# A change to a kernel

A Trainium2 kernel in raw Bass. Each change is traced through the code before it is run; then its result is given, and at the end why.

## The inputs

From the reference program:

~~~python
D_MODEL = 1024
BATCH = 1
SEQ = 512
DEPTH = 2
GRID_W = 64
CTX_LEN = 256
NORM_EPS = 1e-6
SSM_HEADS = 16
SSM_HEAD_DIM = 64
SSM_INNER = SSM_HEADS * SSM_HEAD_DIM
SSM_STATE = 128
SSM_GROUPS = 2
SSM_GN = SSM_GROUPS * SSM_STATE
SSM_XBC = SSM_INNER + 2 * SSM_GN
SSM_PROJ = SSM_INNER + SSM_XBC + 2 * SSM_HEADS
SSM_CONV_W = 5
SSD_CHUNK = 128
DT_MIN = 0.001
DT_MAX = 0.1
NA_HEADS = 16
NA_HEAD_DIM = 64
NA_INNER = NA_HEADS * NA_HEAD_DIM
NA_ROWS = 8
NA_COLS = 16
AB_PROJ = SSM_PROJ + 3 * NA_INNER
AB_OUT = SSM_INNER + NA_INNER
GQA_HEADS = 16
GQA_KV_HEADS = 4
GQA_HEAD_DIM = 64
GQA_Q = GQA_HEADS * GQA_HEAD_DIM
GQA_KV = GQA_KV_HEADS * GQA_HEAD_DIM
GQA_PROJ = GQA_Q + 2 * GQA_KV
Q_BLOCK = 128
ROPE_THETA = 10000.0
N_EXPERTS = 32
N_GROUPS = 8
EXPERTS_PER_GROUP = N_EXPERTS // N_GROUPS
TOP_K = 2
D_EXPERT = 512
MOE_BLOCK = 128
kernel_name = "hybrid_ssd_natten_gqa_moe_prefix_dit"
~~~

The reference program's inputs, by name, type and shape:

~~~text
x: float32 [1, 512, 1024]
c: float32 [1, 1024]
ctx: float32 [1, 256, 1024]
c_ctx: float32 [1024]
w_mod: float32 [2, 1024, 6144]
b_mod: float32 [2, 6144]
norm1_g: float32 [2, 1024]
norm2_g: float32 [2, 1024]
final_g: float32 [1024]
ab_w_in: float32 [1, 1024, 5664]
ab_w_out: float32 [1, 2048, 1024]
ssm_conv_w: float32 [1, 5, 1536]
ssm_conv_b: float32 [1, 1536]
ssm_A_log: float32 [1, 2, 16]
ssm_dt_bias: float32 [1, 2, 16]
ssm_D: float32 [1, 16]
ssm_norm_g: float32 [1, 1024]
na_rpb: float32 [1, 16, 15, 31]
gqa_w_in: float32 [1, 1024, 1536]
gqa_w_out: float32 [1, 1024, 1024]
gqa_q_norm: float32 [1, 64]
gqa_k_norm: float32 [1, 64]
router_w: float32 [1024, 32]
router_bias: float32 [32]
moe_w_gate: float32 [2, 32, 1024, 512]
moe_w_up: float32 [2, 32, 1024, 512]
moe_w_down: float32 [2, 32, 512, 1024]
~~~

## The kernel

This version passes the check below. Parts that the changes do not touch are left out, as marked.

~~~python
from contextlib import ExitStack, contextmanager
import concourse.bass as bass
from concourse import mybir
F32 = mybir.dt.float32
F32R = mybir.dt.float32r
BF16 = mybir.dt.bfloat16
I32 = mybir.dt.int32
ALU = mybir.AluOpType
ACT = mybir.ActivationFunctionType
AX = mybir.AxisListType
P = 128
D = 1024
KD = D // P
N_LAT, N_CTX = 512, 256
LT, CT = N_LAT // P, N_CTX // P
NT = LT + CT
TOK = N_LAT + N_CTX
EPS = 1e-6
HEADS, HD = 16, 64
XBC = 1536
O_Z, O_XBC, O_DT, O_Q, O_K, O_V = 0, 1024, 2560, 2592, 3616, 4640
GRID = 64
NEG = -1.0e30
NE, NG, EPG, DE = 32, 8, 4, 512
CAP = TOK
BLK = 128
MOD = 6 * D
C_IDENT, C_ONES, C_TRIF, C_TRIB, C_TRIS, C_NEGF, C_NEGB = [i * P for i in range(7)]
# ... lines 29 to 38 left out
CONV_W = N_LAT + 4 + N_CTX
RAW_W = CONV_W + 4
class Chain:
    def __init__(self, eng, sem):
        self.eng, self.sem, self.n = eng, sem, 0
    def __call__(self, ins):
        ins.then_inc(self.sem, 1)
        self.n += 1
        self.eng.wait_ge(self.sem, self.n)
class Kernel:
    def __init__(self, nc, ctx, io):
        self.nc, self.ctx, self.io = nc, ctx, io
        self.n_sems, self.stage_sems, self.old_sems = 0, [], []
        self.passed = nc.alloc_semaphore("loop_wait_passed")
        self.base = (nc.sbuf_base + 31) // 32 * 32
        self.at = 0
        def region(name, n):
            self.at += n
            return ctx.enter_context(nc.sbuf_tensor(name, [P, n], F32))[:, :]
# ... lines 58 to 63 stand in the diff
        self.r2, self.r3 = self.r23[:, 0:NT * D], self.r23[:, NT * D:]
        self.const = region("const", C_END)
        self.negb = region("negb", TOK)
        self.identb = region("identb", P // 2)
        self.misc_at = self.at
        self.misc = region("misc", MISC)
        self.ps = ctx.enter_context(nc.psum_tensor("ps", [P, 8, 512], F32))
# ... lines 71 to 74 left out
        self.xT = self.xt_r.rearrange("p (k t) -> p k t", k=KD)
        dram = nc.dram_tensor
        self.mods = dram("mods", (2, 2 * MOD), F32).ap()
        self.rpb_flat = dram("rpb_flat", (1, HEADS * 15 * 31 + 128), F32).ap()
        self.rows = dram("rows", (TOK, D), F32).ap()
        self.slots = dram("slots", (NE * CAP, 2), I32).ap()
        self.pairs = dram("pairs", (2 * TOK, D), F32).ap()
    def overlay(self, name, start, n, dtype=F32):
        return self.nc.alloc_sbuf_tensor_at(name, [P, n], dtype, offset=self.base + 4 * start)[:, :]
    def sem(self, name):
        self.n_sems += 1
        s = self.nc.alloc_semaphore(f"{name}_{self.n_sems}")
        self.stage_sems.append(s)
        return s
    @contextmanager
    def stage(self):
        if self.old_sems:
            self.nc.clear_and_free_semaphores(self.old_sems)
        self.old_sems, self.stage_sems = self.stage_sems, []
        with self.nc.Block() as block:
            yield block
# ... lines 96 to 98 left out
def load_stage(k):
    nc, io = k.nc, k.io
# ... lines 101 to 104 left out
    with k.stage() as block:
# ... lines 106 to 119 left out
        def _(dve):
            dve.memset(pad, 0.0).then_inc(zeroed, 1)
            dve.wait_ge(const_in, 16)
            dve.tensor_copy(k.identb.bitcast(BF16), k.ident)
            negb = k.negb.bitcast(BF16).rearrange("p (g t l) -> p g t l", g=2, t=NT)
            for g, col in enumerate((C_NEGF, C_NEGB)):
                for t in range(NT):
# ... lines 127 to 190 stand in the diff
    shifts = scratch[:, 2 * D:4 * D].rearrange("p (c d) -> p c d", c=2)
    g = scratch[:, 4 * D:5 * D] if mod else gains[:, 0, :]
    xn = scratch[:, 5 * D:7 * D].rearrange("p (s d) -> p s d", s=2)
    junk = scratch[:, 7 * D:8 * D]
    stat = k.misc[:, 0:3 * NT].rearrange("p (a t) -> p a t", a=3)
    dst = rows_out if rows_out is not None else out
    with k.stage() as block:
        @block.sync
        def _(sp):
            sp.dma_start(g, g_row.to_broadcast([P, D])).then_inc(g_in, 16)
            if mod:
                for cond in range(2):
                    sp.dma_start(gains[:, cond, :], k.mod_row(cond, mod[0], mod[1])).then_inc(mod_in, 16)
                    sp.dma_start(shifts[:, cond, :], k.mod_row(cond, mod[0], mod[2])).then_inc(mod_in, 16)
            if prefetch:
                prefetch(sp)
            if dst is not None:
                for i, t in enumerate(tiles):
                    sp.wait_ge(rows_ready, i + 1)
                    sp.dma_start(dst[t * P:(t + 1) * P, :], xn[:, i % 2, :]).then_inc(stored[i % 2], 16)
                for s in range(2):
                    sp.wait_ge(stored[s], 16 * (T // 2))
        @block.scalar
        def _(act):
            link = Chain(act, squared)
# ... lines 216 to 230 stand in the diff
                for cond in range(2):
                    dve.scalar_tensor_tensor(out=gains[:, cond, :], in0=gains[:, cond, :], scalar=1.0, in1=g,
                                             op0=ALU.add, op1=ALU.mult).then_inc(gain_ready, 1)
            dve.wait_ge(root, 1)
            dve.reciprocal(stat[:, 2, 0:T], stat[:, 1, 0:T]).then_inc(rooted, 1)
            dve.wait_ge(rooted, 1)
            if mod:
                dve.wait_ge(gain_ready, 2)
# ... lines 239 to 245 stand in the diff
                last = dve.scalar_tensor_tensor(out=xn[:, i % 2, :], in0=src(t), scalar=stat[:, 2, i:i + 1],
                                                in1=gains[:, cond, :], op0=ALU.mult, op1=ALU.mult)
                if mod:
# ... lines 249 to 340 stand in the diff
        at += n
        return rest[:, at - n:at]
    v["conv"] = part(2 * CONV_W).rearrange("p (s n) -> p s n", s=2)
# ... lines 344 to 364 left out
    for nm in ("dt", "adt", "nac", "eac", "etot", "wst", "u0", "u1"):
        v[nm] = small(NT * 32).rearrange("p (t n) -> p t n", t=NT)
# ... lines 367 to 381 stand in the diff
    par_in, par_T, par_ok = k.sem("conv_par_in"), k.sem("conv_par_T"), k.sem("conv_par_ready")
    bc_in, sel_in = k.sem("ssd_bc_in"), k.sem("sel_in")
    padded, conved, silued, chain = k.sem("pads_zeroed"), k.sem("conved"), k.sem("silued"), k.sem("conv_chain")
    turned, copied = k.sem("xs_turned"), k.sem("xs_copied")
# ... lines 386 to 389 left out
    raw, conv = v["raw"], v["conv"]
# ... lines 391 to 409 left out
        def _(pool):
            for c0 in (0, 2 + N_LAT, RAW_W - 2):
                pad = pool.memset(raw[:, :, c0:c0 + (4 if c0 == 2 + N_LAT else 2)], 0.0)
                pad.then_inc(padded, 1)
# ... lines 414 to 528 left out
    yprod, y_ok, chain = k.sem("ydiag_prod"), k.sem("ydiag_taken"), k.sem("ydiag_chain")
    raw = v["raw"]
# ... lines 531 to 590 left out
            def take(h):
                dve.wait_ge(yprod, h + 1)
                dve.scalar_tensor_tensor(out=y4[:, :, h, :], in0=xs4[:, :, h, :], scalar=v["bc"][:, 64 + h:65 + h],
                                         in1=k.ps[:, 4 + h % 2, 0:NT * HD].rearrange("p (t n) -> p t n", t=NT),
                                         op0=ALU.mult, op1=ALU.add).then_inc(y_ok, 1)
# ... lines 596 to 607 left out
def ssd_states_stage(k, v):
    nc = k.nc
    weighted, off_prod, st_prod = k.sem("x_weighted"), k.sem("yoff_prod"), k.sem("state_prod")
    state_ok, y_ok, chain = k.sem("state_ready"), k.sem("yoff_taken"), k.sem("state_chain")
    raw, S, xw, yo = v["raw"], v["state"], v["xw"], v["yo"]
    order = [[LT, LT + 1] + list(range(LT)), [LT + 1, LT] + list(range(LT))[::-1]]
# ... lines 614 to 622 left out
    with k.stage() as block:
# ... lines 624 to 641 left out
        def _(pool):
            for n, (i, d) in enumerate(steps):
                t = order[d][i]
                if i < NT - 1:
                    if i > 0:
                        pool.wait_ge(st_prod, n - 1)
                    pool.tensor_tensor(heads(xw[:, d, :]), heads(v["xs"][:, t, :]), per_head(v["wst"], t, d),
                                       ALU.mult).then_inc(weighted, 1)
        @block.vector
        def _(dve):
            link = Chain(dve, chain)
            for n, (i, d) in enumerate(steps):
# ... lines 654 to 658 left out
                if i < NT - 1:
                    dve.wait_ge(st_prod, n + 1)
                    if i == 0:
                        dve.tensor_copy(S[:, d, :], st_ps(d)).then_inc(state_ok, 1)
                    else:
# ... lines 664 to 677 stand in the diff
    with k.stage() as block:
        @block.vector
        def _(dve):
            for t in range(0, NT, 2):
                dve.tensor_tensor(v["y"][:, t, :], v["y"][:, t, :], z[:, t, :], ALU.mult)
        @block.gpsimd
# ... lines 684 to 706 stand in the diff
def attention_stage(k, name, qT, kT, vv, oT, n_ctx_units, bias, pt, pt_ctx):
# ... lines 708 to 712 left out
    pv_done, o_ok, chain = k.sem(f"{name}_pv"), k.sem(f"{name}_o_taken"), k.sem(f"{name}_chain")
# ... lines 714 to 716 left out
    bias_in = [k.sem(f"{name}_bias_in{s}") for s in range(2)]
    bias_ok = k.sem(f"{name}_bias_masked")
    groups = []
# ... lines 720 to 730 left out
    with k.stage() as block:
# ... lines 732 to 810 left out
        def _(dve):
# ... lines 812 to 840 left out
            def take(i):
                h, is_ctx, _ = groups[i]
                a, b = (N_LAT, N_LAT + N_CTX) if is_ctx else (0, N_LAT)
                r = (h % 2) * HD
                dve.wait_ge(pv_done, i + 1)
# ... lines 846 to 853 stand in the diff
                    maximum(n)
                if 1 <= n <= N:
                    normalise(n - 1)
# ... lines 857 to 876 stand in the diff
    load_gates.count = 16 * conds
    def evacuate(which, eng, j, ps, link):
        t, n = where[j]
# ... lines 880 to 886 stand in the diff
    logit, sig, chain = k.sem("logits"), k.sem("sigmoid"), k.sem("route_chain")
    mask_ok, ranked, dest_ok = k.sem("choice_mask"), k.sem("ranks"), k.sem("slots_known")
    fill_ok, filled, put, idx_in = k.sem("fill_made"), k.sem("table_filled"), k.sem("slots_put"), k.sem("slots_in")
    at = 0
    def part(*shape):
# ... lines 892 to 902 left out
    rw = part(KD, NE)
    rb = part(NE)
    s, sb, prod = part(T, NE), part(T, NE), part(T, NE)
# ... lines 906 to 910 left out
    M = part(T, NE)
# ... lines 912 to 922 left out
        def _(sp):
            sp.dma_start(rw, io["router_w"].rearrange("(k p) e -> p k e", p=P)).then_inc(rw_in, 16)
            sp.dma_start(rb, io["router_bias"].rearrange("(a e) -> a e", a=1).to_broadcast([P, NE])).then_inc(rb_in, 16)
            sp.wait_ge(fill_ok, 2)
            sp.dma_start(k.slots.rearrange("(p n) w -> p n w", p=P), fill).then_inc(filled, 16)
            sp.wait_ge(put, 2 * T * 16)
            sp.dma_start(r["idxs"], k.slots.rearrange("(e c) w -> c e w", c=CAP)[0:P]).then_inc(idx_in, 16)
            sp.wait_ge(idx_in, 16)
# ... lines 931 to 958 left out
        def _(act):
            act.wait_ge(logit, 1)
            act.activation(s, k.ps[:, 7, 0:T * NE].rearrange("p (t e) -> p t e", t=T), ACT.Sigmoid).then_inc(sig, 1)
# ... lines 962 to 1017 left out
    W = KD * DE
    raw = k.overlay("expert_raw", k.results_at, 3 * W)
    parts = k.overlay("expert_parts", k.big_at, 6 * W, F32R)
# ... lines 1021 to 1023 left out
    for i, (nm, kk) in enumerate((("wg", KD), ("wu", KD), ("wd", DE // P))):
# ... lines 1025 to 1034 left out
    r["xT"] = [[tiles(turned, (2 * s + j) * D, KD, P) for j in range(2)] for s in range(2)]
    hidden = k.overlay("expert_hidden_T", k.big_at + 6 * W + 2 * D, 2 * DE, F32R)
    r["hT"] = [tiles(hidden, j * DE, DE // P, P) for j in range(2)]
    plain = k.overlay("more_rows_T", k.big_at, D + 2 * DE)
    r["more_xT"], r["more_hT"], r["more_sg"] = tiles(plain, 0, KD, P), tiles(plain, D, DE // P, P), plain[:, D + DE:]
    r["w_in"] = {n: [k.nc.alloc_semaphore(f"{n}{p}_in_{k.n_sems}") for p in range(2)] for n in KINDS}
    r["gate"] = k.xt_r[:, 4 * D:6 * D].rearrange("p (c d) -> p c d", c=2)
    return r
KINDS = ("wg", "wu", "wd")
def load_piece(k, layer, r, eng, n, p, e):
    src = k.io[{"wg": "moe_w_gate", "wu": "moe_w_up", "wd": "moe_w_down"}[n]]
# ... lines 1046 to 1050 left out
def split_products(pe, out, stat, move, first=True, last=True):
    for i, (a, b) in enumerate(THREE):
        mm = pe.matmul(out, stat[a], move[b], start=(first and i == 0), stop=(last and i == 2))
    return mm
# ... lines 1055 to 1078 left out
    hi_ok = {n: k.sem(f"{n}_high") for n in KINDS}
    lo_ok = {n: k.sem(f"{n}_low") for n in KINDS}
    used = {n: k.sem(f"{n}_prod") for n in KINDS}
    x_in, y_out = k.sem("rows_in"), k.sem("pair_rows_out")
    x_turned, xhi_ok, xT_ok, silu_ok, hid_ok = (k.sem("rows_T"), k.sem("rows_T_high"), k.sem("rows_T_low"),
                                                k.sem("gate_silu"), k.sem("hidden"))
# ... lines 1085 to 1094 left out
        k.stage_sems += [s for n in KINDS for s in r["w_in"][n]]
# ... lines 1096 to 1181 left out
            def high(n, p, e):
                act.wait_ge(r["w_in"][n][p], 16 * (e + 1))
                wait_from(act, used[n], 2 * e - 1 + p)
                act.activation(piece(r[n + "_hi"], p), piece(r[n], p), ACT.Copy).then_inc(hi_ok[n], 1)
# ... lines 1186 to 1221 left out
            def low(n, p, e):
                dve.wait_ge(hi_ok[n], 2 * e + 1 + p)
                dve.tensor_tensor(piece(r[n + "_lo"], p), piece(r[n], p), piece(r[n + "_hi"], p).bitcast(F32),
                                  ALU.subtract).then_inc(lo_ok[n], 1)
            def low_rows_T(s, e):
                dve.wait_ge(xhi_ok, e + 1)
                dve.tensor_tensor(r["xT"][s][1], x_ps, r["xT"][s][0].bitcast(F32), ALU.subtract).then_inc(xT_ok, 1)
# ... lines 1229 to 1252 left out
    nc, io = k.nc, k.io
    w_in, idx_in, x_in, y_out = k.sem("more_w_in"), k.sem("more_idx_in"), k.sem("more_rows_in"), k.sem("more_pairs_out")
    gu_done, d_done, x_turned, xT_ok = k.sem("more_gu"), k.sem("more_down"), k.sem("more_rows_T"), k.sem("more_rows_T_copied")
    silu_ok, hid_ok, h_turned, hT_ok, y_ok = (k.sem("more_silu"), k.sem("more_hidden"), k.sem("more_hidden_T"),
                                              k.sem("more_hidden_T_copied"), k.sem("more_y"))
    J = T * P // BLK - 1
    wg, wu, wd, yo, hid, xb, idx = [r[n] for n in ("wg", "wu", "wd", "yo", "hid", "xb")] + [r["idx"][0]]
    xT, hT, sg = r["more_xT"], r["more_hT"], r["more_sg"]
# ... lines 1261 to 1278 left out
        def _(pool):
            more = pool.value_load(r["more"][0:1, 0:1], min_val=0, max_val=1)
            with pool.If(more > 0):
                for n in blocks(pool):
                    wait_alone(k, pool, idx_in, 16 * n)
                    gather_rows(k, pool, xb, idx).then_inc(x_in, 16)
                    wait_alone(k, pool, y_ok, n)
                    scatter_rows(k, pool, T, yo, idx).then_inc(y_out, 16)
                    wait_alone(k, pool, y_out, 16 * n)
# ... lines 1288 to 1331 left out
        def _(dve):
            more = dve.value_load(r["more"][0:1, 0:1], min_val=0, max_val=1)
            with dve.If(more > 0):
                for n in blocks(dve):
                    dve.wait_ge(silu_ok, n)
                    dve.tensor_tensor(hid, sg, k.ps[:, 1, :], ALU.mult).then_inc(hid_ok, 1)
                    dve.wait_ge(d_done, n)
                    dve.tensor_copy(yo, k.ps[:, 2:4, :].rearrange("p a n -> p (a n)")).then_inc(y_ok, 1)
def combine_stage(k, layer, T, r):
    nc = k.nc
    gate_in, chain, done = k.sem("moe_gate_in"), k.sem("combine_chain"), k.sem("combined")
# ... lines 1343 to 1345 left out
    with k.stage() as block:
        @block.sync
        def _(sp):
            for cond in range(conds):
                sp.dma_start(r["gate"][:, cond, :], k.mod_row(cond, layer, 5)).then_inc(gate_in, 16)
            for t in range(T):
                if t >= 2:
                    sp.wait_ge(done, t - 1)
                for c in range(2):
                    sp.dma_start(buf[:, t % 2, c, :], k.pairs[(c * T + t) * P:(c * T + t + 1) * P, :])\
                        .then_inc(y_in[t % 2], 16)
        @block.vector
        def _(dve):
            link = Chain(dve, chain)
            dve.wait_ge(gate_in, 16 * conds)
            for t in range(T):
# ... lines 1362 to 1366 left out
                link(dve.tensor_tensor(a, a, r["gate"][:, 0 if t < LT else 1, :], ALU.mult))
                dve.tensor_tensor(k.h[:, t, :], k.h[:, t, :], a, ALU.add).then_inc(done, 1)
def moe(k, layer, T, xT_scratch):
# ... lines 1370 to 1374 left out
    norm_stage(k, lambda t: k.h[:, t, :], range(T), k.io["norm2_g"][layer:layer + 1, :], (layer, 4, 3), k.xT,
               k.rw[:, 0:8 * D], rows_out=k.rows, prefetch=first_expert)
    router_stage(k, T, r)
# ... lines 1378 to 1391 stand in the diff
    KV = 4
    H2 = HD // 2
    g_in, tab, chain, sq, root = k.sem("qk_gain_in"), k.sem("rope_tables"), k.sem("rope_chain"), k.sem("qk_squared"), k.sem("qk_root")
    q_ok, k_ok, v_ok, turned, copied = k.sem("q_roped"), k.sem("k_roped"), k.sem("v_doubled"), k.sem("qk_T"), k.sem("qk_T_copied")
    q, kv = g["q"], g["kv"]
# ... lines 1397 to 1400 left out
    at = 128 + 8 * LT * H2
    sq_q = g["small"][:, at:at + LT * HEADS].rearrange("p (t h) -> p t h", t=LT)
    sq_k = g["small"][:, at + 64:at + 64 + NT * KV].rearrange("p (t h) -> p t h", t=NT)
    tmp = g["tmp"]
# ... lines 1405 to 1408 left out
    with k.stage() as block:
        @block.sync
        def _(sp):
            sp.dma_start(gains[:, 0, :], io["gqa_q_norm"].to_broadcast([P, HD])).then_inc(g_in, 16)
            sp.dma_start(gains[:, 1, :], io["gqa_k_norm"].to_broadcast([P, HD])).then_inc(g_in, 16)
# ... lines 1414 to 1432 left out
        def _(pool):
            vh = kv[:, :, KV * HD:2 * KV * HD].rearrange("p t (h n) -> p t h n", n=HD)
            for c in range(2):
                for t in range(NT):
                    op = pool.tensor_copy(g["vd"][:, t, :, c * HD:(c + 1) * HD], vh[:, t])
            op.then_inc(v_ok, 1)
# ... lines 1439 to 1476 left out
        def _(pe):
            for i in range(LT + NT):
                if i >= 2:
                    pe.wait_ge(copied, i - 1)
# ... lines 1481 to 1484 left out
                else:
                    t = i - NT
                    pe.wait_ge(q_ok, t + 1)
                    for c in range(KD):
                        tr = pe.transpose(k.ps[:, 2 * (i % 2) + c // 4, (c % 4) * P:(c % 4 + 1) * P],
# ... lines 1490 to 1510 stand in the diff
    pt_ctx = k.rw[:, 20224:20224 + 4 * N_CTX].rearrange("p (s k t) -> p s k t", s=2, k=CT)
    def rows_of(ap, h, a, b):
        r = (h % 2) * HD
# ... lines 1514 to 1544 stand in the diff
        load_stage(k)
        modulation_stage(k)
# ... lines 1547 to 1573 left out
    for col, f in ((C_COS, np.cos), (C_SIN, np.sin)):
# ... lines 1575 to 1583 left out
def kernel(**inputs):
# ... lines 1585 to 1589 left out
    arrays, io = {}, {}
    const, sel = shape_constants()
    for name, a in [(n, inputs[n]) for n in _INS] + [("const", const), ("sel", sel)]:
        a = _np.ascontiguousarray(a)
        arrays[f"in_{name}_dram"] = a
        io[name] = nc.dram_tensor(f"in_{name}_dram", a.shape, _mybir.dt.from_np(a.dtype), kind="ExternalInput").ap()
# ... lines 1596 to 1600 left out
~~~

## The check

Each version is built for the chip and then run in the instruction-level simulator with its race detector on. The run must end, and the outputs must be finite and agree with the reference within bounds. A version can fail by a data race, a semaphore race, a deadlock, NaN or inf, wrong values, a read of memory that it has not written, or a refusal by the build. The simulator fills memory that was never written with NaN and refuses most reads of bytes that still belong to an earlier tile.

## Change 1, to the kernel above

~~~diff
--- before.py
+++ after.py
@@ -58,6 +58,7 @@
         self.h = region("stream", NT * D).rearrange("p (t d) -> p t d", t=NT)
         self.big_at = self.at
         self.xt_r = region("xt", NT * D)
+        self.work_at = self.at
         self.rw = region("work", 21600)
         self.results_at = self.at
         self.r23 = region("results", 2 * NT * D)
@@ -127,64 +128,62 @@
                     dve.tensor_copy(negb[:, g, t, :], k.const[:, col:col + P])
 def modulation_stage(k):
     nc, io = k.nc, k.io
-    cond_in, cond_T, cond_ready = k.sem("cond_in"), k.sem("cond_T"), k.sem("cond_ready")
-    bias_in, prod_done, added, stored = k.sem("bmod_in"), k.sem("mod_prod"), k.sem("mod_added"), k.sem("mods_out")
-    SLOTS, CH = 4, 512
-    w_in = [k.sem(f"wmod_in{s}") for s in range(SLOTS)]
-    n_chunks = 2 * MOD // CH
+    cond_in, cond_T, silu_ok, hi_ok = k.sem("cond_in"), k.sem("cond_T"), k.sem("cond_silu"), k.sem("cond_high")
+    CH = 512
     c_rows = k.misc[0:16, 0:P]
     c_cols = k.misc[:, P:P + 16]
-    wring = k.rw[:, 0:SLOTS * KD * CH].rearrange("p (s k n) -> p s k n", s=SLOTS, k=KD)
-    row = k.r23[0:2, :]
+    parts = k.overlay("cond_parts", k.misc_at + 2 * P, 32, F32R)
+    c_hi, c_lo = parts[:, 0:16], parts[:, 16:32]
     with k.stage() as block:
         @block.sync
         def _(sp):
             sp.dma_start(c_rows[0:8, :], io["c"].rearrange("a (k p) -> (a k) p", p=P)).then_inc(cond_in, 16)
             sp.dma_start(c_rows[8:16, :], io["c_ctx"].rearrange("(k p) -> k p", p=P)).then_inc(cond_in, 16)
-            for cond in range(2):
-                sp.dma_start(row[cond:cond + 1, :],
-                             io["b_mod"].rearrange("(a l) n -> a (l n)", a=1)).then_inc(bias_in, 16)
-            for j in range(n_chunks):
-                layer, c0 = divmod(j * CH, MOD)
-                if j >= SLOTS:
-                    sp.wait_ge(prod_done, j - SLOTS + 1)
-                sp.dma_start(wring[:, j % SLOTS],
-                             io["w_mod"][layer, :, c0:c0 + CH].rearrange("(k p) n -> p k n", p=P))\
-                    .then_inc(w_in[j % SLOTS], 16)
-            sp.wait_ge(added, n_chunks)
-            sp.dma_start(k.mods, row).then_inc(stored, 16)
-            sp.wait_ge(stored, 16)
-        @block.scalar
-        def _(act):
-            act.wait_ge(cond_T, 1)
-            act.activation(c_cols, k.ps[:, 7, 0:16], ACT.Silu).then_inc(cond_ready, 1)
         @block.tensor
         def _(pe):
             pe.wait_ge(cond_in, 32)
             pe.transpose(k.ps[:, 7, 0:16], c_rows, k.ident[0:16, 0:16]).then_inc(cond_T, 1)
-            pe.wait_ge(cond_ready, 1)
-            for j in range(n_chunks):
-                pe.wait_ge(w_in[j % SLOTS], 16 * (j // SLOTS + 1))
-                if j >= 4:
-                    pe.wait_ge(added, j - 3)
-                for kk in range(KD):
-                    mm = pe.matmul(k.ps[0:2, j % 4, :], c_cols[:, kk:16:8], wring[:, j % SLOTS, kk, :],
-                                   start=(kk == 0), stop=(kk == KD - 1))
-                mm.then_inc(prod_done, 1)
+        @block.scalar
+        def _(act):
+            act.wait_ge(cond_T, 1)
+            act.activation(c_cols, k.ps[:, 7, 0:16], ACT.Silu).then_inc(silu_ok, 1)
+            act.wait_ge(silu_ok, 1)
+            act.activation(c_hi, c_cols, ACT.Copy).then_inc(hi_ok, 1)
         @block.vector
         def _(dve):
-            dve.wait_ge(bias_in, 32)
-            for j in range(n_chunks):
-                dve.wait_ge(prod_done, j + 1)
-                part = row[:, j * CH:(j + 1) * CH]
-                dve.tensor_tensor(part, k.ps[0:2, j % 4, :], part, ALU.add).then_inc(added, 1)
-def norm_stage(k, src, tiles, g_row, mod, xT, scratch, rows_out=None, out=None, prefetch=None):
+            dve.wait_ge(hi_ok, 1)
+            dve.tensor_tensor(c_lo, c_cols, c_hi.bitcast(F32), ALU.subtract)
+    row = k.r23[0:2, :]
+    stored = k.nc.alloc_semaphore("mods_out")
+    def load_bias(sp, sem):
+        for cond in range(2):
+            sp.dma_start(row[cond:cond + 1, :], io["b_mod"].rearrange("(a l) n -> a (l n)", a=1)).then_inc(sem, 16)
+    load_bias.count = 32
+    def operands(kk, w):
+        return (c_hi[:, kk:16:8], c_lo[:, kk:16:8]), w
+    groups = []
+    for j in range(2 * MOD // CH):
+        layer, c0 = divmod(j * CH, MOD)
+        groups.append((pieces_of(io["w_mod"][layer], c0, CH, 4), [([2, CH], operands, "v")]))
+    def store(sp):
+        sp.dma_start(k.mods, row).then_inc(stored, 16)
+        sp.wait_ge(stored, 16)
+    def evacuate(which, eng, j, ps, link):
+        part = row[:, j * CH:(j + 1) * CH]
+        return eng.tensor_tensor(part, ps, part, ALU.add)
+    product_stage(k, "mod", groups, rings(k, "mod", k.work_at, 4, k.work_at + 8192, 3), evacuate, load_bias, store)
+def norm_stage(k, src, tiles, g_row, mod, xT, scratch, rows_out=None, out=None, prefetch=None,
+               split=None):
     nc = k.nc
     T = len(tiles)
     g_in, mod_in = k.sem("gain_in"), k.sem("mod_in")
     squared, root, rooted = k.sem("squared"), k.sem("root"), k.sem("rstd")
     rows_ready, gain_ready, chain = k.sem("rows_ready"), k.sem("gain_ready"), k.sem("norm_chain")
     turned, copied = k.sem("turned"), k.sem("turned_copied")
+    hi_ok, lo_ok = k.sem("turned_high"), k.sem("turned_low")
+    turning = xT is not None or split is not None
+    def turned_ps(i):
+        return k.ps[:, 2 * (i % 2):2 * (i % 2) + 2, :].rearrange("p a (b c) -> p (a b) c", c=P)
     stored = [k.sem(f"rows_stored{s}") for s in range(2)]
     nr = 2 if mod else 1
     gains = scratch[:, 0:nr * D].rearrange("p (c d) -> p c d", c=nr)
@@ -216,15 +215,21 @@
             for i, t in enumerate(tiles):
                 link(act.activation(junk, src(t), ACT.Square, accum_out=stat[:, 0, i:i + 1]))
             act.activation(stat[:, 1, 0:T], stat[:, 0, 0:T], ACT.Sqrt, bias=k.eps, scale=1.0 / D).then_inc(root, 1)
-            if xT is not None:
+            if turning:
                 for i, t in enumerate(tiles):
                     act.wait_ge(turned, i + 1)
-                    act.activation(xT[:, :, t * P:(t + 1) * P],
-                                   k.ps[:, 2 * (i % 2):2 * (i % 2) + 2, :].rearrange("p a (b c) -> p (a b) c", c=P),
-                                   ACT.Copy).then_inc(copied, 1)
+                    if split:
+                        act.activation(split[0][:, :, t * P:(t + 1) * P], turned_ps(i), ACT.Copy).then_inc(hi_ok, 1)
+                    if xT is not None:
+                        act.activation(xT[:, :, t * P:(t + 1) * P], turned_ps(i), ACT.Copy).then_inc(copied, 1)
         @block.vector
         def _(dve):
             link = Chain(dve, chain)
+            def low(i):
+                t = tiles[i]
+                dve.wait_ge(hi_ok, i + 1)
+                dve.tensor_tensor(split[1][:, :, t * P:(t + 1) * P], turned_ps(i),
+                                  split[0][:, :, t * P:(t + 1) * P].bitcast(F32), ALU.subtract).then_inc(lo_ok, 1)
             dve.wait_ge(g_in, 16)
             if mod:
                 dve.wait_ge(mod_in, 64)
@@ -239,7 +244,7 @@
             for i, t in enumerate(tiles):
                 cond = (0 if t < LT else 1) if mod else 0
                 if i >= 2:
-                    if xT is not None:
+                    if turning:
                         dve.wait_ge(turned, i - 1)
                     if dst is not None:
                         dve.wait_ge(stored[i % 2], 16 * (i // 2))
@@ -249,92 +254,153 @@
                     link(last)
                     last = dve.tensor_tensor(xn[:, i % 2, :], xn[:, i % 2, :], shifts[:, cond, :], ALU.add)
                 last.then_inc(rows_ready, 1)
-        if xT is not None:
+                if split and i >= 1:
+                    low(i - 1)
+            if split:
+                low(T - 1)
+        if turning:
             @block.tensor
             def _(pe):
                 for i in range(T):
                     pe.wait_ge(rows_ready, i + 1)
                     if i >= 2:
-                        pe.wait_ge(copied, i - 1)
+                        if xT is not None:
+                            pe.wait_ge(copied, i - 1)
+                        if split:
+                            pe.wait_ge(lo_ok, i - 1)
                     for kk in range(KD):
                         tr = pe.transpose(k.ps[:, 2 * (i % 2) + kk // 4, (kk % 4) * P:(kk % 4 + 1) * P],
                                           xn[:, i % 2, kk * P:(kk + 1) * P], k.ident)
                     tr.then_inc(turned, 1)
-def product_stage(k, name, chunks, ring, jobs, evacuate, extra=None):
-    nc = k.nc
-    R = len(ring)
+def product_stage(k, name, groups, ring, evacuate, extra=None, finish=None):
+    raw_ring, high_ring, low_ring = ring
+    R, S = len(raw_ring), len(high_ring)
     w_in = [k.sem(f"{name}_w_in{s}") for s in range(R)]
+    hi_ok, lo_ok, used = k.sem(f"{name}_w_high"), k.sem(f"{name}_w_low"), k.sem(f"{name}_w_used")
     prod = k.sem(f"{name}_prod")
     taken = {"v": k.sem(f"{name}_taken_v"), "s": k.sem(f"{name}_taken_s")}
     chain = k.sem(f"{name}_chain")
     extra_in = k.sem(f"{name}_extra_in")
-    last_use = [max(j for j, job in enumerate(jobs) if c in job[0]) for c in range(len(chunks))]
-    order = [sum(1 for job in jobs[:j + 1] if job[3] == jobs[j][3]) for j in range(len(jobs))]
-    def slot(c):
-        kk, n = chunks[c].shape[1], chunks[c].shape[2]
-        return ring[c % R][:, 0:kk * n].rearrange("p (k n) -> p k n", k=kk)
+    jobs = [job for _, js in groups for job in js]
+    order = [sum(1 for job in jobs[:j + 1] if job[2] == jobs[j][2]) for j in range(len(jobs))]
+    pieces, runs = [], []
+    first_job = 0
+    for ps, js in groups:
+        for i, piece in enumerate(ps):
+            runs.append((len(pieces), i == 0, i == len(ps) - 1, range(first_job, first_job + len(js))))
+            pieces.append(piece)
+        first_job += len(js)
+    def slot(slots, c):
+        _, kk, n = pieces[c][0].shape
+        return slots[c % len(slots)][:, 0:kk * n].rearrange("p (k n) -> p k n", k=kk)
+    def bank(j):
+        (m, n), _, _ = jobs[j]
+        return k.ps[0:m, j % 8, 0:n]
+    def free_slot(eng, c):
+        if c >= S:
+            _, _, last, js = runs[c - S]
+            if last:
+                eng.wait_ge(prod, js[-1] + 1)
+            else:
+                eng.wait_ge(used, sum(1 for run in runs[:c - S + 1] if not run[2]))
+    def split_and_take(which, eng, split):
+        link = Chain(eng, chain)
+        for c in range(min(S, len(pieces))):
+            split(c)
+        for c, _, last, js in runs:
+            for j in js:
+                if last and jobs[j][2] == which:
+                    eng.wait_ge(prod, j + 1)
+                    evacuate(which, eng, j, bank(j), link).then_inc(taken[which], 1)
+            if c + S < len(pieces):
+                split(c + S)
     with k.stage() as block:
         @block.sync
         def _(sp):
-            n_extra = extra(sp, extra_in) if extra else 0
-            for c, src in enumerate(chunks):
+            for c, (src, _) in enumerate(pieces):
                 if c >= R:
-                    sp.wait_ge(prod, max(last_use[:c - R + 1]) + 1)
-                sp.dma_start(slot(c), src).then_inc(w_in[c % R], 16)
+                    sp.wait_ge(lo_ok, c - R + 1)
+                sp.dma_start(slot(raw_ring, c), src).then_inc(w_in[c % R], 16)
+                if c == 0 and extra:
+                    extra(sp, extra_in)
+            if finish:
+                for which in taken:
+                    if any(job[2] == which for job in jobs):
+                        sp.wait_ge(taken[which], sum(1 for job in jobs if job[2] == which))
+                finish(sp)
         @block.tensor
         def _(pe):
-            for j, (used, shape, operands, _) in enumerate(jobs):
-                for c in used:
-                    pe.wait_ge(w_in[c % R], 16 * (c // R + 1))
-                for i in range(j - 8, j - 7):
-                    if i >= 0:
-                        pe.wait_ge(taken[jobs[i][3]], order[i])
-                pairs = operands([slot(c) for c in used])
-                for i, (lhsT, rhs) in enumerate(pairs):
-                    mm = pe.matmul(k.ps[0:shape[0], j % 8, 0:shape[1]], lhsT, rhs,
-                                   start=(i == 0), stop=(i == len(pairs) - 1))
-                mm.then_inc(prod, 1)
-        def take(which, eng):
-            link = Chain(eng, chain)
-            for j, job in enumerate(jobs):
-                if job[3] == which:
-                    eng.wait_ge(prod, j + 1)
-                    evacuate(which, eng, j, k.ps[0:job[1][0], j % 8, 0:job[1][1]], link)\
-                        .then_inc(taken[which], 1)
+            for c, first, last, js in runs:
+                pe.wait_ge(lo_ok, c + 1)
+                hi, lo = slot(high_ring, c), slot(low_ring, c)
+                for j in js:
+                    if first and j >= 8:
+                        pe.wait_ge(taken[jobs[j - 8][2]], order[j - 8])
+                    for kk in range(hi.shape[1]):
+                        stat, move = jobs[j][1](pieces[c][1] + kk, (hi[:, kk, :], lo[:, kk, :]))
+                        mm = split_products(pe, bank(j), stat, move, first and kk == 0,
+                                            last and kk == hi.shape[1] - 1)
+                    if last:
+                        mm.then_inc(prod, 1)
+                    elif j == js[-1]:
+                        mm.then_inc(used, 1)
         @block.scalar
         def _(act):
-            take("s", act)
+            def high(c):
+                act.wait_ge(w_in[c % R], 16 * (c // R + 1))
+                free_slot(act, c)
+                act.activation(slot(high_ring, c), slot(raw_ring, c), ACT.Copy).then_inc(hi_ok, 1)
+            split_and_take("s", act, high)
         @block.vector
         def _(dve):
             if extra:
                 dve.wait_ge(extra_in, extra.count)
-            take("v", dve)
+            def low(c):
+                dve.wait_ge(hi_ok, c + 1)
+                dve.tensor_tensor(slot(low_ring, c), slot(raw_ring, c), slot(high_ring, c).bitcast(F32),
+                                  ALU.subtract).then_inc(lo_ok, 1)
+            split_and_take("v", dve, low)
+def rings(k, name, raw_at, n_raw, split_at, n_split, size=2048):
+    raw = k.overlay(f"{name}_raw", raw_at, n_raw * size)
+    parts = k.overlay(f"{name}_parts", split_at, 2 * n_split * size, F32R)
+    return ([raw[:, s * size:(s + 1) * size] for s in range(n_raw)],
+            [parts[:, 2 * s * size:(2 * s + 1) * size] for s in range(n_split)],
+            [parts[:, (2 * s + 1) * size:(2 * s + 2) * size] for s in range(n_split)])
+def split_views(k, name, hi_at, lo_at, n):
+    return tuple(k.overlay(f"{name}_{part}", at, KD * n, F32R).rearrange("p (k t) -> p k t", k=KD)
+                 for part, at in (("high", hi_at), ("low", lo_at)))
 def copy_out(which, eng, dst, src, scale=None):
     if which == "s":
         return eng.activation(dst, src, ACT.Copy, scale=1.0 if scale is None else scale)
     if scale is None:
         return eng.tensor_copy(dst, src)
     return eng.tensor_scalar(dst, src, scale, None, ALU.mult)
-def weight_chunk(w, col, n):
-    return w[:, col:col + n].rearrange("(k p) n -> p k n", p=P)
-def channel_major_jobs(k, chunk, n_tiles, jobs, dsts, dst_of):
+def pieces_of(w, col, n, depth):
+    return [(w[a * P:(a + depth) * P, col:col + n].rearrange("(k p) n -> p k n", p=P), a)
+            for a in range(0, w.shape[0] // P, depth)]
+def channel_major_group(x, pieces, n_tiles, groups, dsts, dst_of):
+    jobs = []
     for ct in range(n_tiles):
         for part, (a, b) in enumerate(((0, N_LAT), (N_LAT, TOK))):
-            def operands(w, ct=ct, a=a, b=b):
-                return [(w[0][:, kk, ct * P:(ct + 1) * P], k.xT[:, kk, a:b]) for kk in range(KD)]
-            jobs.append(([chunk], [P, b - a], operands, "vs"[len(jobs) % 2]))
+            def operands(kk, w, ct=ct, a=a, b=b):
+                return [part_[:, ct * P:(ct + 1) * P] for part_ in w], [x_[:, kk, a:b] for x_ in x]
+            jobs.append(([P, b - a], operands, "vs"[len(jobs) % 2]))
             dsts.append(dst_of(ct, part, a, b))
-def token_major_jobs(k, chunk, n, tiles, jobs, dsts, dst_of, engine=None):
+    groups.append((pieces, jobs))
+def token_major_group(x, pieces, n, tiles, groups, dsts, dst_of, engine=None):
+    jobs = []
     for t in tiles:
-        def operands(w, t=t):
-            return [(k.xT[:, kk, t * P:(t + 1) * P], w[0][:, kk, 0:n]) for kk in range(KD)]
-        jobs.append(([chunk], [P, n], operands, engine or "vs"[len(jobs) % 2]))
+        def operands(kk, w, t=t):
+            return [x_[:, kk, t * P:(t + 1) * P] for x_ in x], w
+        jobs.append(([P, n], operands, engine or "vs"[len(jobs) % 2]))
         dsts.append(dst_of(t))
+    groups.append((pieces, jobs))
 def ssd_views(k):
     v = {}
     v["raw"] = k.rw[:, 0:12 * RAW_W].rearrange("p (c n) -> p c n", c=12)
     rest = k.rw[:, 12 * RAW_W:]
-    v["ring"] = [rest[:, s * 4096:(s + 1) * 4096] for s in range(3)]
+    rest_at = k.work_at + 12 * RAW_W
+    v["ring"] = rings(k, "xbc", rest_at, 2, rest_at + 4096, 2)
     at = 0
     def part(n):
         nonlocal at
@@ -367,15 +433,14 @@
     v["rowf"] = small(TOK)[0:16, :]
     v["rowb"] = small(TOK)[0:16, :]
     return v
-def ssd_project_stage(k, v):
+def ssd_project_stage(k, v, x):
     w = k.io["ab_w_in"][0]
-    chunks = [weight_chunk(w, O_XBC + i * 512, 512) for i in range(3)] + [weight_chunk(w, O_DT, 32)]
-    jobs, dsts = [], []
-    for c in range(3):
-        channel_major_jobs(k, c, 4, jobs, dsts,
-                           lambda ct, part, a, b, c=c: v["raw"][:, 4 * c + ct, 2 + a + 4 * part:2 + b + 4 * part])
-    token_major_jobs(k, 3, 32, range(NT), jobs, dsts, lambda t: v["dt"][:, t, :])
-    product_stage(k, "xbc", chunks, v["ring"], jobs,
+    groups, dsts = [], []
+    for c in range(6):
+        channel_major_group(x, pieces_of(w, O_XBC + c * 256, 256, KD), 2, groups, dsts,
+                            lambda ct, part, a, b, c=c: v["raw"][:, 2 * c + ct, 2 + a + 4 * part:2 + b + 4 * part])
+    token_major_group(x, pieces_of(w, O_DT, 32, KD), 32, range(NT), groups, dsts, lambda t: v["dt"][:, t, :])
+    product_stage(k, "xbc", groups, v["ring"],
                   lambda which, eng, j, ps, link: copy_out(which, eng, dsts[j], ps))
 def conv_stage(k, v):
     nc, io = k.nc, k.io
@@ -664,14 +729,27 @@
                         link(dve.tensor_tensor(heads(S[:, d, :]), heads(S[:, d, :]), per_head(v["etot"], t, d),
                                                ALU.mult))
                         dve.tensor_tensor(S[:, d, :], S[:, d, :], st_ps(d), ALU.add).then_inc(state_ok, 1)
-def gate_stage(k, v):
+def split_stage(k, plain, parts):
+    hi_ok = k.sem("split_high")
+    with k.stage() as block:
+        @block.scalar
+        def _(act):
+            for kk in range(0, KD, 2):
+                act.activation(parts[0][:, kk:kk + 2, :], plain[:, kk:kk + 2, :], ACT.Copy).then_inc(hi_ok, 1)
+        @block.vector
+        def _(dve):
+            for kk in range(0, KD, 2):
+                dve.wait_ge(hi_ok, kk // 2 + 1)
+                dve.tensor_tensor(parts[1][:, kk:kk + 2, :], plain[:, kk:kk + 2, :],
+                                  parts[0][:, kk:kk + 2, :].bitcast(F32), ALU.subtract)
+def gate_stage(k, v, x):
     w = k.io["ab_w_in"][0]
-    chunks = [weight_chunk(w, O_Z + i * 512, 512) for i in range(2)]
-    jobs, dsts = [], []
+    groups, dsts = [], []
     for c in range(2):
-        token_major_jobs(k, c, 512, range(NT), jobs, dsts, lambda t, c=c: (t, c), engine="s")
+        token_major_group(x, pieces_of(w, O_Z + c * 512, 512, 4), 512, range(NT), groups, dsts, lambda t, c=c: (t, c),
+                          engine="s")
     z = k.rw[:, 0:6144].rearrange("p (t n) -> p t n", t=NT)
-    product_stage(k, "z", chunks, v["ring"], jobs,
+    product_stage(k, "z", groups, rings(k, "z", k.work_at + 6144, 3, k.work_at + 12288, 2),
                   lambda which, eng, j, ps, link: eng.activation(
                       z[:, dsts[j][0], dsts[j][1] * 512:(dsts[j][1] + 1) * 512], ps, ACT.Silu))
     nc = k.nc
@@ -684,23 +762,22 @@
         def _(pool):
             for t in range(1, NT, 2):
                 pool.tensor_tensor(v["y"][:, t, :], v["y"][:, t, :], z[:, t, :], ALU.mult)
-def na_project_stage(k, n):
+def na_project_stage(k, n, x):
     w = k.io["ab_w_in"][0]
-    chunks = [weight_chunk(w, o + i * 512, 512) for o in (O_Q, O_K, O_V) for i in range(2)]
-    jobs, dsts = [], []
-    for c in range(4):
-        dst = n["qT"] if c < 2 else n["kT"]
-        channel_major_jobs(k, c, 4, jobs, dsts,
-                           lambda ct, part, a, b, c=c, dst=dst: (dst[:, 4 * (c % 2) + ct, a:b], c < 2, c < 2 and part == 0))
-    for c in range(4, 6):
-        token_major_jobs(k, c, 512, range(NT), jobs, dsts,
-                         lambda t, c=c: (n["v"][:, t, (c - 4) * 512:(c - 3) * 512], False, False))
+    groups, dsts = [], []
+    for c in range(8):
+        dst = n["qT"] if c < 4 else n["kT"]
+        channel_major_group(x, pieces_of(w, O_Q + c * 256, 256, 4), 2, groups, dsts,
+                            lambda ct, part, a, b, c=c, dst=dst: (dst[:, 2 * (c % 4) + ct, a:b], c < 4, c < 4 and part == 0))
+    for c in range(2):
+        token_major_group(x, pieces_of(w, O_V + c * 512, 512, 2), 512, range(NT), groups, dsts,
+                          lambda t, c=c: (n["v"][:, t, c * 512:(c + 1) * 512], False, False))
     def evacuate(which, eng, j, ps, link):
         dst, is_q, latent_q = dsts[j]
         if latent_q:
             dst, ps = backwards(dst), ps.rearrange("p (u t) -> p u t", t=P)
         return copy_out(which, eng, dst, ps, HD ** -0.5 if is_q else None)
-    product_stage(k, "naqkv", chunks, n["ring"], jobs, evacuate)
+    product_stage(k, "naqkv", groups, n["ring"], evacuate)
 def backwards(ap):
     (ps, pn), (step, n) = ap.ap
     return bass.AP(ap.tensor, ap.offset + (P - 1) * step, [[ps, pn], [P * step, n // P], [-step, P]])
@@ -846,8 +923,10 @@
                 src = k.ps[r:r + HD, 6 + i % 2, 0:b - a]
                 if bias is not None and not is_ctx:
                     src = backwards(src)
-                dve.tensor_copy(oT[r:r + HD, h // 2, a:b].rearrange("p (u t) -> p u t", t=P),
-                                src if len(src.shape) == 3 else src.rearrange("p (u t) -> p u t", t=P)).then_inc(o_ok, 1)
+                src = src if len(src.shape) == 3 else src.rearrange("p (u t) -> p u t", t=P)
+                hi, lo = [x[r:r + HD, h // 2, a:b].rearrange("p (u t) -> p u t", t=P) for x in oT]
+                link(dve.tensor_copy(hi, src))
+                dve.tensor_tensor(lo, src, hi.bitcast(F32), ALU.subtract).then_inc(o_ok, 1)
             i = 0
             for n in range(N + 5):
                 if n < N:
@@ -857,20 +936,13 @@
                 while i < len(groups) and groups[i][2] <= n - 4:
                     take(i)
                     i += 1
-def output_stage(k, name, w, lhs_tiles, tiles, layer, ring, scratch):
-    n_half = w.shape[0] // (KD * P)
+def output_stage(k, name, w, x, tiles, layer, ring):
     conds = 2 if len(tiles) > LT else 1
-    chunks = [w[a * D:(a + 1) * D, n * 512:(n + 1) * 512].rearrange("(k p) n -> p k n", p=P)
-              for n in range(2) for a in range(n_half)]
-    gate = scratch[:, 0:2 * D].rearrange("p (c d) -> p c d", c=2)
-    tmp = scratch[:, 2 * D:2 * D + 1024].rearrange("p (s n) -> p s n", s=2)
-    jobs, where = [], []
+    gate = k.misc[:, 0:2 * D].rearrange("p (c d) -> p c d", c=2)
+    tmp = k.misc[:, 2 * D:2 * D + 1024].rearrange("p (s n) -> p s n", s=2)
+    groups, where = [], []
     for n in range(2):
-        for t in tiles:
-            def operands(ws, t=t):
-                return [(lhs_tiles(a * KD + kk, t), ws[a][:, kk, :]) for a in range(n_half) for kk in range(KD)]
-            jobs.append(([n * n_half + a for a in range(n_half)], [P, 512], operands, "v"))
-            where.append((t, n))
+        token_major_group(x, pieces_of(w, n * 512, 512, 4), 512, tiles, groups, where, lambda t, n=n: (t, n), engine="v")
     def load_gates(sp, sem):
         for cond in range(conds):
             sp.dma_start(gate[:, cond, :], k.mod_row(cond, layer, 2)).then_inc(sem, 16)
@@ -880,7 +952,7 @@
         cols = slice(n * 512, (n + 1) * 512)
         link(eng.tensor_tensor(tmp[:, j % 2, :], ps, gate[:, 0 if t < LT else 1, cols], ALU.mult))
         return eng.tensor_tensor(k.h[:, t, cols], k.h[:, t, cols], tmp[:, j % 2, :], ALU.add)
-    product_stage(k, name, chunks, ring, jobs, evacuate, load_gates)
+    product_stage(k, name, groups, ring, evacuate, load_gates)
 def router_stage(k, T, r):
     nc, io = k.nc, k.io
     rw_in, rb_in = k.sem("router_w_in"), k.sem("router_b_in")
@@ -1378,14 +1450,14 @@
     experts_stage(k, layer, T, r)
     more_blocks_stage(k, layer, T, r)
     combine_stage(k, layer, T, r)
-def gqa_project_stage(k, g):
+def gqa_project_stage(k, g, x):
     w = k.io["gqa_w_in"][0]
-    chunks = [weight_chunk(w, i * 512, 512) for i in range(3)]
-    jobs, dsts = [], []
+    groups, dsts = [], []
     for c in range(2):
-        token_major_jobs(k, c, 512, range(LT), jobs, dsts, lambda t, c=c: g["q"][:, t, c * 512:(c + 1) * 512])
-    token_major_jobs(k, 2, 512, range(NT), jobs, dsts, lambda t: g["kv"][:, t, :])
-    product_stage(k, "gqkv", chunks, g["ring"], jobs,
+        token_major_group(x, pieces_of(w, c * 512, 512, 4), 512, range(LT), groups, dsts,
+                          lambda t, c=c: g["q"][:, t, c * 512:(c + 1) * 512])
+    token_major_group(x, pieces_of(w, 1024, 512, 4), 512, range(NT), groups, dsts, lambda t: g["kv"][:, t, :])
+    product_stage(k, "gqkv", groups, g["ring"],
                   lambda which, eng, j, ps, link: copy_out(which, eng, dsts[j], ps))
 def gqa_rope_stage(k, g):
     nc, io = k.nc, k.io
@@ -1490,21 +1562,27 @@
                                           q[:, t, c * P:(c + 1) * P], k.ident)
                 tr.then_inc(turned, 1)
 def layer_even(k):
-    norm_stage(k, lambda t: k.h[:, t, :], range(NT), k.io["norm1_g"][0:1, :], (0, 1, 0), k.xT, k.rw[:, 0:8 * D])
+    W, R2, R3 = k.work_at, k.results_at, k.results_at + NT * D
+    x = split_views(k, "xbc_x", R2, R3, TOK)
+    norm_stage(k, lambda t: k.h[:, t, :], range(NT), k.io["norm1_g"][0:1, :], (0, 1, 0), k.xT, k.rw[:, 0:8 * D], split=x)
     v = ssd_views(k)
-    ssd_project_stage(k, v)
+    ssd_project_stage(k, v, x)
     conv_stage(k, v)
     ssd_diagonal_stage(k, v)
     ssd_states_stage(k, v)
-    gate_stage(k, v)
-    yT = k.r2.rearrange("p (c t) -> p c t", c=KD)
-    norm_stage(k, lambda t: v["y"][:, t, :], range(NT), k.io["ssm_norm_g"][0:1, :], None, yT, k.rw[:, 9312:9312 + 8 * D])
+    x = split_views(k, "x", R2, k.big_at, TOK)
+    split_stage(k, k.xT, x)
+    gate_stage(k, v, x)
+    y = split_views(k, "ssd_y", W, W + NT * D, TOK)
+    norm_stage(k, lambda t: v["y"][:, t, :], range(NT), k.io["ssm_norm_g"][0:1, :], None, None, k.rw[:, 12288:12288 + 8 * D],
+               split=y)
+    output_stage(k, "about_ssd", k.io["ab_w_out"][0, 0:D], y, range(NT), 0, rings(k, "about_ssd", R3, 3, W + 2 * NT * D, 2))
     n = {"qT": k.rw[:, 0:6144].rearrange("p (c t) -> p c t", c=KD),
-         "v": k.rw[:, 6144:12288].rearrange("p (t n) -> p t n", t=NT),
-         "kT": k.r3.rearrange("p (c t) -> p c t", c=KD),
-         "ring": [k.rw[:, 12288 + s * 4096:12288 + (s + 1) * 4096] for s in range(2)]}
-    na_project_stage(k, n)
-    oT = k.rw[:, 12288:18432].rearrange("p (c t) -> p c t", c=KD)
+         "kT": k.rw[:, 6144:12288].rearrange("p (c t) -> p c t", c=KD),
+         "v": k.rw[:, 12288:18432].rearrange("p (t n) -> p t n", t=NT),
+         "ring": rings(k, "naqkv", W + 18432, 3, R3, 3, 1024)}
+    na_project_stage(k, n, x)
+    oT = split_views(k, "na_o", R2, R3, TOK)
     bias = {"tile": k.rw[:, 18432:18432 + 2 * 14 * GRID].rearrange("p (s r c) -> p s r c", s=2, r=14),
             "mask": k.const[:, C_NAMASK:C_NAMASK + GRID]}
     pt = k.xt_r.rearrange("p (s k t) -> p s k t", s=2, k=NT)
@@ -1514,31 +1592,32 @@
         return ap[r:r + HD, h // 2, a:b]
     attention_stage(k, "na", lambda h, u: rows_of(n["qT"], h, u * P, (u + 1) * P), lambda h, a, b: rows_of(n["kT"], h, a, b),
                     lambda h, kt: n["v"][:, kt, (h // 2) * P:(h // 2 + 1) * P], oT, CT, bias, pt, pt_ctx)
-    output_stage(k, "about", k.io["ab_w_out"][0],
-                 lambda kk, t: (yT if kk < KD else oT)[:, kk % KD, t * P:(t + 1) * P], range(NT), 0,
-                 [k.rw[:, s * 4096:(s + 1) * 4096] for s in range(3)], k.xt_r)
+    output_stage(k, "about_na", k.io["ab_w_out"][0, D:2 * D], oT, range(NT), 0, rings(k, "about_na", W, 4, W + 8192, 3))
 def layer_odd(k):
-    norm_stage(k, lambda t: k.h[:, t, :], range(NT), k.io["norm1_g"][1:2, :], (1, 1, 0), k.xT, k.rw[:, 0:8 * D])
+    W = k.work_at
+    x = split_views(k, "gqa_x", k.big_at, W, TOK)
+    norm_stage(k, lambda t: k.h[:, t, :], range(NT), k.io["norm1_g"][1:2, :], (1, 1, 0), None, k.rw[:, 6144:6144 + 8 * D],
+               split=x)
     g = {"q": k.r2[:, 0:4096].rearrange("p (t n) -> p t n", t=LT),
          "kv": k.r3[:, 0:3072].rearrange("p (t n) -> p t n", t=NT),
-         "ring": [k.rw[:, 9312 + s * 4096:9312 + (s + 1) * 4096] for s in range(3)],
+         "ring": rings(k, "gqkv", W + 6144, 3, W + 12288, 2),
          "small": k.misc,
          "kd": k.rw[:, 0:3072].rearrange("p (t h n) -> p t h n", t=NT, h=4),
          "vd": k.rw[:, 3072:6144].rearrange("p (t h n) -> p t h n", t=NT, h=4),
          "qT": k.rw[:, 6144:10240].rearrange("p (c t) -> p c t", c=KD),
          "kT": k.rw[:, 10240:13312].rearrange("p (c t) -> p c t", c=4),
          "tmp": k.rw[:, 13312:21600]}
-    gqa_project_stage(k, g)
+    gqa_project_stage(k, g, x)
     gqa_rope_stage(k, g)
-    oT = k.rw[:, 13312:17408].rearrange("p (c t) -> p c t", c=KD)
+    oT = split_views(k, "gqa_o", W + 13312, W + 17408, N_LAT)
     pt = k.xt_r.rearrange("p (s k t) -> p s k t", s=2, k=NT)
     def half(h):
         return slice((h % 2) * HD, (h % 2) * HD + HD)
     attention_stage(k, "gqa", lambda h, u: g["qT"][half(h), h // 2, u * P:(u + 1) * P],
                     lambda h, a, b: g["kT"][half(h), h // 4, a:b], lambda h, kt: g["vd"][:, kt, h // 4, :],
                     oT, 0, None, pt, None)
-    output_stage(k, "gqaout", k.io["gqa_w_out"][0], lambda kk, t: oT[:, kk, t * P:(t + 1) * P], range(LT), 1,
-                 [k.rw[:, s * 4096:(s + 1) * 4096] for s in range(3)], k.xt_r)
+    output_stage(k, "gqaout", k.io["gqa_w_out"][0], oT, range(LT), 1,
+                 rings(k, "gqaout", W, 2, W + 4096, 2))
 def build(nc, io):
     with ExitStack() as ctx:
         k = Kernel(nc, ctx, io)
~~~

### Trace

1. Hunks in order.
- Kernel: `work_at` records the offset of the work region; no allocation moves.
- modulation_stage: the SiLU result is split into `c_hi`/`c_lo` (F32R, misc words 256..287), then a product_stage runs 24 one-job groups.
- norm_stage: optional `split` output; new `hi_ok`, `lo_ok`; PSUM banks 0-3.
- product_stage: raw/high/low rings, `used`, `pieces`, `runs`, eight PSUM banks.
- Helpers: `rings`, `split_views`, `pieces_of`, `*_group`.
- ssd, gate, na and gqa projections and output_stage move to groups; `split_stage` is new.
- attention `take` writes high and low. layer_even and layer_odd re-place buffers.

2. Modulation. ACT writes `c_cols`, waits `silu_ok` 1, writes `c_hi`, increments `hi_ok`; DVE waits `hi_ok` 1, which also covers `c_cols`. `c_lo` has no increment, but its reader sits in the next Block. Misc use: 0..127 rows, 128..143 columns, 256..287 parts; disjoint. Columns `kk:16:8` pick kk and kk+8, one per condition, matching the row loads. The bias gives 2 x 16 = 32 = `load_bias.count`, and DVE waits for that before its first add. `finish` waits `taken["v"]` 24, stores, and waits 16 on a semaphore outside the stage lists, so no clear meets it.

3. Is the norm loop circular? DVE trip 0 makes rows 1. Trip 1 makes rows 2, then `low(0)` waits `hi_ok` 1; ACT needs `turned` 1, PE needs `rows_ready` 1, already given. Trip 2 waits `turned` 1, makes rows 3, and runs `low(1)`: PE index 1 has no slot wait. PE index 2 needs `lo_ok` 1, from trip 1. Trip 5 runs `low(4)`, whose PE index 4 needs `lo_ok` 3, from `low(2)` in trip 3. After the loop comes `low(5)`. No cycle.

4. Norm PSUM. In layer_even's first norm both `split` and `xT` are set. ACT reads `turned_ps(i)` for high, increments `hi_ok`, then reads the same two banks for `xT`; DVE, released by `hi_ok`, reads them too. Nothing orders the second ACT read against the DVE read. The Trainium skill's PSUM page says ScalarE-read with VectorE-read on one bank and quadrant collides on the chip. As a data race it is read against read, with no bytes changed between; whether the detector counts it is not settled by the printed lines. Both finish before PE rewrites: index i waits `copied` i-1 and `lo_ok` i-1. This stays an open risk.

5. product_stage with mod numbers: 48 pieces, R=4, S=3. ACT high(0..2) needs `w_in`; at c=0 (not last) `split(3)` waits `used` 1; at c=1 DVE takes job 0 after `prod` 1, then split(4) waits `prod` 1. Piece 5 reuses run 2: runs 0 and 2 are not last, so `used` 2. Middle piece 24 reuses run 21 (last, job 10): `prod` 11. Last piece 47 reuses run 44, first of group 22: `used` 23. All match PE's increments. Sync loads piece 4 after `lo_ok` 1; low(0) follows high(0), so both raw readers are done. The low slot is guarded through ACT's free wait and `hi_ok`.

6. Can PE and the takers lock? gate has 12 "s" jobs, 4 pieces, S=2. ACT: high 0,1; c=0: split(2) waits `used` 1; c=1: takes 0..5, split(3) waits `prod` 6. PE run 2 job 8 waits `taken` s 1, supplied. For naqkv, job 37 waits job 29 (group 7) and job 43 waits job 35 (first token group), both evacuated at an earlier group's last piece. Groups have at most 6 jobs, so no bank is reused while its own group is open. `order` counts per engine over all jobs, so the restart of "vs" in each group is harmless. Start is set once per bank on the first piece and stop on the last; each job owns its bank.

7. Space of the rings, in words from work. mod: 8192 + 12288 = 20480 of 21600. xbc: from 9312, 4096 + 8192 ends at 21600 exactly. Pieces are 8x256 = 2048 or 8x32. z: data to 6144, raw to 12288, parts to 20480. naqkv size 1024: 4x256 and 2x512 fit; raw 18432..21504, parts 6144 in R3. about_na 8192+12288. gqkv 6144..12288..20480. gqaout ends at 12288, below `gqa_o` at 13312.

8. Do the x parts survive? xbc x: R2/R3 during the projection. `dt` lies in `small`, whose base is left out, so this overlap cannot be checked. After states, split_stage writes high to R2 and low in place over xT at `big_at`: same [P,8,768] layout. ACT reads kk..kk+1 before `hi_ok` kk/2+1 lets DVE overwrite that slice, and later ACT slices are other bytes. Where is y? The old code read y while writing r2, with z at 0..6143, a ring from 9312 and xT in xt; 6144 words fit only in r3. So the buffers of gate and split leave y alone. The y norm reads r3, writes rw 0..12287, scratch 12288..20479. about_ssd then overwrites r3, when y is dead, and leaves R2 and xt for na_project.

9. Attention placement: `na_o` in R2/R3 replaces the dead x high and ring parts; pt uses xt (x low dead); v stays at rw 12288..18431, bias from 18432. gqa: x high in xt, low rw 0..6143, scratch from 6144; q and kv in r2, r3; `gqa_o` ends at 21504. No live overlap.

10. `take`: hi copy is linked, so the subtract reads finished data; `src` is PSUM, hi SBUF at the same start partition, and `o_ok` rises after the last read. `link` is created in left-out lines.

11. output_stage: gates and tmp take misc 0..3071. MISC's value and the place of `k.eps` are left out. Splitting the output weight into rows 0..1023 and 1024..2047 keeps the sum: both are gated and added to h in separate stages, and attention does not read h.

12. Operands. `matmul` gets F32R for both sides, written as F32R by ACT Copy (in `take` by DVE `tensor_copy`) and DVE subtract, the pattern of `high`/`low` in experts. Stationary [P,2] with step 8 and moving widths of 32 and 256 are new; the Trainium skill states no rule against them. Values: hi·hi plus two cross terms drop only lo·lo, so the error is tiny, though router choices near a tie could shift.

13. Weighing. No certain fault on the printed lines. The riskiest access is the ACT/DVE pair reading one bank in the first norm. The lines `pe.wait_ge(copied, i - 1)` and `pe.wait_ge(lo_ok, i - 1)` close it against the only writer, leaving read against read. Behind it rank misc's size and a routing flip. The forecast is a pass.

Verdict before the run: it passes the check (chance of passing: 73 in 100).

### Result

The version failed with a data race.

~~~text
PsumBankConflict: PSUM bank conflict (core 0): DVE READ(ps) and the earlier Activation READ(ps) both use PSUM bank 0, partitions 0-31, and nothing orders them: the earlier instruction is Activation instruction #59 and engine DVE is only synchronized with Activation instructions through #58.
Prior Instruction I-1211 : ACT Activation out=[dt.float32@xt_set:[[6144, 128], [768, 8], [1, 128]]] in=[dt.float32@ps_set:[[4096, 128], [1, 1024]], 0, 1, 0] func=ActivationFunctionType.Copy  update:S[turned_copied_31]++1
Current Instruction I-1244 : DVE TensorTensor wait:S[turned_high_32]>=1 out=[dt.float32r@xbc_x_low_1181_set:[[6144, 128], [768, 8], [1, 128]]] in=[dt.float32@ps_set:[[4096, 128], [1, 1024]], dt.float32@xbc_x_high_1180_set:[[6144, 128], [768, 8], [1, 128]]] op=AluOpType.subtract  update:S[turned_low_33]++1
~~~

## Trying a fix

Step 4 names this pair. Activation #59 is I-1211, the `xT` copy; DVE's I-1244 waits `turned_high_32`, raised by #58, so both read bank 0 unordered. The last ACT read must raise `hi_ok`: copying `xT` first achieves this without another wait. No other printed place repeats it.

~~~diff
--- before.py
+++ after.py
@@ -219,8 +219,8 @@
                 for i, t in enumerate(tiles):
                     act.wait_ge(turned, i + 1)
+                    if xT is not None:
+                        act.activation(xT[:, :, t * P:(t + 1) * P], turned_ps(i), ACT.Copy).then_inc(copied, 1)
                     if split:
                         act.activation(split[0][:, :, t * P:(t + 1) * P], turned_ps(i), ACT.Copy).then_inc(hi_ok, 1)
-                    if xT is not None:
-                        act.activation(xT[:, :, t * P:(t + 1) * P], turned_ps(i), ACT.Copy).then_inc(copied, 1)
         @block.vector
         def _(dve):
~~~

With the swap `hi_ok` i+1 follows both ACT reads of tile i, so `low(i)` reads its two banks alone. ACT's next tile uses the other pair, and PE still waits `copied` and `lo_ok`. Counts and space stay unchanged. The later stages were not reached in the failed run: the unprinted base of `small`, or a routing flip, could still show. A pass is more likely than not. Chance of passing: 77 in 100.

The patched version passed the check.

The run confirms that one order per tile between ACT's `xT` copy and `low(i)` cures the fault, in the simulator only, as the patched version was not run on a chip. It gives up only the overlap of those two reads. "The last ACT read must raise `hi_ok`" is too strong: an added DVE wait on `copied`, where `xT` is set, would order them too. The sizes of `small` and `MISC` remain unseen.

## Why change 1 failed

The rule that decides the case is in the message and on the Trainium skill's PSUM page: two engines on one bank and 32-partition quadrant at once collide, reads against reads included. Before the change only ACT read `turned_ps(i)`'s banks in this stage, so no second reader existed. On a chip an overlap would give `PSUM_COLLISION`, status 1004, and mostly wrong data for the readers.

The trace in hindsight. Step 4 found the exact pair, "Nothing orders the second ACT read against the DVE read", and even cited the collision rule. It then weighed it as "read against read, with no bytes changed between" and left it open. That two reads change no bytes does not answer that rule, so the pair should have weighed against a pass.

Step 13 rightly said that `pe.wait_ge(copied, i - 1)` and `pe.wait_ge(lo_ok, i - 1)` close the access against the only writer, but it went wrong in forecasting a pass with the pair of reads left over. Those waits order PE's rewrite after both readers; they put nothing between ACT and DVE. The single wait in `low`, set beside the two ACT instructions in printed order, showed the fault.

Step 8 is loose: from "6144 words fit only in r3" it infers where y lies, but `v["y"]`'s definition is left out, so that stays likely. Step 6's counts hold: job 37 waits on job 29, and job 43 on job 35.

To carry over. When a change adds a second engine as reader of a PSUM bank, check that each of its accesses is ordered, before or after, against every access by the first engine to that bank and quadrant, not just against the one producing its operand; two reads conflict too.
